# mLSTM/gdn mixing, cross-attention and mixture-of-experts layer with layer norms

A Trainium2 kernel in Tile, and a series of changes to it. Each change is traced through the code, then its result is given.

The kernel mixes 256 tokens through two recurrent branches, adds cross-attention, and then sends the tokens through 32 experts taken in 16 pairs. Expert weights stream from DRAM in [128, 2048] chunks. `slot_of` deals these chunks in a 20-entry cycle over ring 1 (3 slots), ring 0 (6), the six `SLOTS2` tags and ring 3 (5), and `prefetch` queues them in reading order, ahead of use. Each pair but the last reads `gu` of its first expert, `dn` of the expert before it (after pair 0), `gu` of its second expert and `dn` of its first, and matmuls add the results into four PSUM banks `acc`. Once, at pair `OVERFLOW_AT`, `overflow` runs a `tc.If` block that repeats the experts for tokens beyond 64 slots. Tile orders accesses by tile and slot, while `nc.ordered` keeps GpSimd and the tensor engine in program order during the pairs.

## The inputs

The reference program's inputs, by name, type and shape:

~~~text
x: float32 [1, 256, 1024]
mem: float32 [1, 256, 1024]
w_in: float32 [1, 1024, 3600]
mlstm_b_i: float32 [1, 4]
mlstm_b_f: float32 [1, 4]
mlstm_norm_w: float32 [1, 512]
gdn_conv_w: float32 [1, 4, 1536]
gdn_a_log: float32 [1, 4]
gdn_dt_bias: float32 [1, 4]
gdn_norm_w: float32 [1, 128]
w_out: float32 [1, 1024, 1024]
ln1_g: float32 [1, 1024]
ln1_b: float32 [1, 1024]
xa_wq: float32 [1, 1024, 1024]
xa_wk: float32 [1, 1024, 1024]
xa_wv: float32 [1, 1024, 1024]
xa_wo: float32 [1, 1024, 1024]
ln2_g: float32 [1, 1024]
ln2_b: float32 [1, 1024]
router_w: float32 [1, 1024, 32]
router_b: float32 [1, 32]
exp_w_gu: float32 [1, 32, 1024, 2048]
exp_b_gu: float32 [1, 32, 2048]
exp_w_down: float32 [1, 32, 1024, 1024]
exp_b_down: float32 [1, 32, 1024]
ln3_g: float32 [1, 1024]
ln3_b: float32 [1, 1024]
~~~

## The kernel

This version passes the check below. Parts that the changes do not touch are left out, as marked.

~~~python
import math
from contextlib import ExitStack
import concourse.bass as bass
import concourse.tile as tile
from concourse import mybir
from concourse.masks import make_identity
from concourse._compat import with_exitstack
F32 = mybir.dt.float32
F32R = mybir.dt.float32r
BF16 = mybir.dt.bfloat16
I32 = mybir.dt.int32
U32 = mybir.dt.uint32
AF = mybir.ActivationFunctionType
ALU = mybir.AluOpType
AX = mybir.AxisListType
P = 128
D = 1024
KT = 8
T = 256
NH = 4
NE = 32
SLOTS = 64
ALPHA = 2.0 ** 0.25
LN_EPS = 1e-5
NORM_EPS = 1e-6
BIG = 1.0e30
OFF = 10000.0
RSQRT_MAGIC = 1597463007.0
C_MLQ, C_MLK, C_MLV, C_MLO = 0, 256, 512, 1024
C_IF, C_GQ, C_GK, C_GV, C_GZ, C_BA = 1536, 1544, 2056, 2568, 3080, 3592
ORDER = "gk0 mv0 gk1 mk0 mq0 gq0 gv0 mo0 mv1 gv1 gz0 gq1 mo1 gz1"
N_WARM3 = 5
RINGS = (6, 3, 6, 5)
WARM = 10
EARLY = 3
OVERFLOW_AT = 11
SLOTS2 = ("mth", "mtl", "kTh", "kTl", "vmh", "vml")
class Lanes:
    def __init__(self):
        self.now, self.lanes = 0.0, []
    def add(self, gen, delay=0.0):
        self.lanes.append([self.now + delay, gen])
    def run(self, main):
        blocked = None
        while True:
            lane = next((l for l in self.lanes if l[0] <= self.now), None)
            if lane is not None:
                self.step(lane)
            elif blocked is None or blocked():
                blocked = None
                try:
                    got = next(main)
                except StopIteration:
                    return
                if callable(got):
                    blocked = got
                else:
                    self.now += got
            else:
                self.now = min(l[0] for l in self.lanes)
    def step(self, lane):
        try:
            busy, later = next(lane[1])
            self.now += busy
            lane[0] = self.now + later
        except StopIteration:
            self.lanes.remove(lane)
    def drain(self):
        while self.lanes:
            lane = min(self.lanes, key=lambda l: l[0])
            self.now = max(self.now, lane[0])
            self.step(lane)
class Engines:
    def __init__(self, tc):
        self.tc, self.nc, self.ordered = tc, tc.nc, set()
    def __getattr__(self, n):
        e = getattr(self.nc, n)
        return InOrder(self.tc, e) if n in self.ordered else e
class InOrder:
    def __init__(self, tc, eng):
        self.tc, self.eng = tc, eng
    def __getattr__(self, n):
        f = getattr(self.eng, n)
        return lambda *a, **k: self.tc.keep_in_program_order(f(*a, **k))
@with_exitstack
def kernel_body(
    ctx: ExitStack,
    tc: tile.TileContext,
    x, x_t, mem_t, w_in, small, mlstm_norm_w, gdn_norm_w, w_out, ln1_g, ln1_b, xa_wq, xa_wk, xa_wv, xa_wo, ln2_g, ln2_b, ln2_c,
    router_w, router_b, exp_w_gu, exp_b_gu, exp_w_down, exp_b_down, ln3_g, ln3_b,
    out,
    dbg=None,
    n_experts=NE,
    slots=SLOTS,
):
    nc = Engines(tc)
    nc.ordered = {"gpsimd"}
    dbg = dbg or {}
    cst = ctx.enter_context(tc.tile_pool(name="cst", bufs=1, side="left"))
    psp = ctx.enter_context(tc.tile_pool(name="psp", bufs=1, space=bass.MemoryType.PSUM))
    def psum(name):
        return psp.tile([P, 512], F32, tag="tr", name=name, bufs=2)
    def tap(name, ap, sl):
        if name in dbg:
            nc.sync.dma_start(dbg[name][sl], ap)
    ident = cst.tile([P, P], F32, tag="ident", name="ident")
    make_identity(nc, ident)
    rings = [ctx.enter_context(tc.tile_pool(name="ring0", bufs=RINGS[0], side="left"))]
    taken2 = []
    def chunk(name, r=0):
        if r == 2:
            taken2.append(name)
            return at([P, 2048], SLOTS2[(len(taken2) - 1) % 6], name=name)
        return rings[r].tile([P, 2048], F32, tag=f"w{r}", name=name)
    com = ctx.enter_context(tc.tile_pool(name="com", bufs=1, side="left"))
    cw_s = ExitStack()
    cw = cw_s.enter_context(tc.tile_pool(name="cw", bufs=1, side="left"))
    mix_s = ExitStack()
    mix = mix_s.enter_context(tc.tile_pool(name="mix", bufs=1, side="right"))
    def ct(shape, tag, dtype=F32, name=None, bufs=None):
        return com.tile(shape, dtype, tag=tag, name=name or tag, bufs=bufs)
    def wt(shape, tag, dtype=F32, name=None, bufs=None):
        return cw.tile(shape, dtype, tag=tag, name=name or tag, bufs=bufs)
    def ft(shape, tag, dtype=F32, name=None, bufs=None):
        return mix.tile(shape, dtype, tag=tag, name=name or tag, bufs=bufs)
# ... lines 126 to 129 left out
    xs = (ct([P, KT, T], "xth", F32R), ct([P, KT, T], "xtl", F32R))
    xt_in = chunk("xt_in").rearrange("p (k t) -> p k t", k=KT)
    for q in range(4):
        nc.sync.dma_start(xt_in[:, 2 * q:2 * q + 2, :], x_t[q * 256:q * 256 + 256, :].rearrange("(k p) t -> p k t", p=P))
    sml = ft([P, 178], "sml")
    junk0 = ft([P, 1], "junk0")
# ... lines 136 to 147 left out
    class Block:
        def __init__(self, src, c0, name, then=None, rows=None):
            self.src, self.c0, self.name, self.then, self.rows = src, c0, name, then, rows
        def load(self):
            if self.rows is not None:
                self.tv = chunk(self.name).rearrange("p (k c) -> p k c", k=4)
                nc.sync.dma_start(self.tv, self.src[0, self.rows * 512:self.rows * 512 + 512, self.c0:self.c0 + 512]
                                  .rearrange("(k p) c -> p k c", p=P))
                self.parts = [None, None]
                return
            self.tv = chunk(self.name).rearrange("p (k c) -> p k c", k=KT)
            for ks in [slice(k, k + 2) for k in (0, 2, 4, 6)] if self.name == "gk0" else (slice(0, KT),):
                nc.sync.dma_start(self.tv[:, ks, :],
                                  self.src[0, ks.start * P:ks.stop * P, self.c0:self.c0 + 256].rearrange("(k p) c -> p k c", p=P))
            if self.then is not None:
                self.then()
            self.parts = [None, None]
        def split(self, hf):
# ... lines 166 to 170 left out
            for ks in (slice(0, 2), slice(2, 4)) if self.name == "gk0" else (slice(0, 4),):
                src = self.tv[:, hf * 4:hf * 4 + 4][:, ks] if self.rows is None else self.tv[:, :, hf * 256:hf * 256 + 256]
                i = nc.scalar.activation(hi[:, ks], src, AF.Copy)
                j = eng.tensor_sub(lo[:, ks], src, hi[:, ks])
                if self.name == "gk0":
                    pin(i)
# ... lines 177 to 180 left out
    def products(pieces):
# ... lines 182 to 186 left out
        def ahead(i):
            n = blocks.index(pieces[min(i, len(pieces) - 1)]["blk"])
            while loaded[0] < len(blocks) and loaded[0] <= n + RINGS[0] - 2:
                blocks[loaded[0]].load()
                loaded[0] += 1
            while cut[0] < len(pieces) and cut[0] <= i + (2 if i else 1):
                pieces[cut[0]]["blk"].split(pieces[cut[0]]["part"])
                cut[0] += 1
# ... lines 195 to 225 left out
    def pp(name):
        return psp.tile([P, 512], F32, tag="pp", name=name, bufs=2)
    def sv(name):
        return psp.tile([P, 512], F32, tag="sv", name=name, bufs=4)
    def transpose_split(src, c, xs, bank=psum, qs=(0, 1), later=0.0):
        for q in qs:
            ps = bank("ps_tr")
            pv = ps.rearrange("p (k t) -> p k t", k=4)
            for i in range(4):
                k = q * 4 + i
                nc.tensor.transpose(pv[:, i, :], src[:, k * P:k * P + P], ident)
            nc.scalar.activation(xs[0][:, q * 4:q * 4 + 4, c * P:c * P + P], pv, AF.Copy)
            nc.vector.tensor_sub(xs[1][:, q * 4:q * 4 + 4, c * P:c * P + P], pv,
                                 xs[0][:, q * 4:q * 4 + 4, c * P:c * P + P])
            yield 0.86, later
    def xs_pair(tag="xt"):
        return (ct([P, KT, T], tag + "h", F32R), ct([P, KT, T], tag + "l", F32R))
    def rsqrt(o, a, t):
        nc.vector.tensor_scalar(t.bitcast(I32), a.bitcast(I32), 1, None, ALU.logical_shift_right)
        nc.vector.tensor_scalar(o.bitcast(I32), t.bitcast(I32), -1.0, RSQRT_MAGIC, ALU.mult, ALU.add)
        for _ in range(3):
            nc.vector.tensor_tensor(t, o, o, ALU.mult)
            nc.vector.scalar_tensor_tensor(t, a, -0.5, t, ALU.mult, ALU.mult)
            nc.vector.scalar_tensor_tensor(o, t, 1.5, o, ALU.add, ALU.mult)
    def rsqrt_from(o, a, s, t):
        nc.vector.reciprocal(o, s)
        nc.vector.tensor_tensor(t, o, o, ALU.mult)
        nc.vector.scalar_tensor_tensor(t, a, -0.5, t, ALU.mult, ALU.mult)
        nc.vector.scalar_tensor_tensor(o, t, 1.5, o, ALU.add, ALU.mult)
    def v4(a):
        return a.rearrange("p (h s) -> p h s", h=NH)
    def bc2(m):
        return m.unsqueeze(1).to_broadcast([P, 2, P])
    def bc4(m):
        return m.unsqueeze(1).to_broadcast([P, NH, P])
    done = set()
    def wait(*flags):
        while not all(f in done for f in flags):
            yield 0.0, 0.4
# ... lines 265 to 291 left out
    RA = ft([64, T], "RA")
    RD = ft([64, T], "RD")
    RB = ft([32, T], "RB")
    RC = ft([64, P], "RC")
# ... lines 296 to 390 left out
    def conv_silu(ps, blk, o):
        y = ft([P, T], "cv_y", bufs=2)
        s = ft([P, T], "cv_s", bufs=2)
        nc.scalar.activation(y, ps, AF.Copy, scale=convw[:, 3, blk:blk + 1])
        for sh in range(1, 4):
            nc.vector.scalar_tensor_tensor(y[:, sh:T], ps[:, 0:T - sh], convw[:, 3 - sh, blk:blk + 1], y[:, sh:T],
                                           ALU.mult, ALU.add)
        nc.scalar.activation(s, y, AF.Tanh)
        nc.vector.scalar_tensor_tensor(o, s, 1.0, y, ALU.add, ALU.mult)
# ... lines 400 to 539 left out
    XY = [(ft([P, 2, 2, P], f"X{c}"), ft([P, 2, 2, P], f"Y{c}")) for c in range(2)]
    def solve_start():
        for c in range(2):
            for t in XY[c]:
                yield 0.0, 2.4
                nc.gpsimd.tensor_copy(t.rearrange("p a r s -> p (a r) s"), bc4(ident))
    def solve(c):
        nn = Nm[c]
        X, Y = XY[c]
        def diag(t, lv, pr=None):
            b = 2 ** lv
            n = P // (2 * b)
            v = t[:, 0, 0, :] if pr is None else t[:, 0, pr, :]
            part = list(v.ap[0])
            return bass.AP(tensor=v.tensor, offset=v.offset,
                           ap=[part, [2 * b, n if pr is not None else 2 * n], [2 * P + b, 2], [1, b]])
        def packed(ps, lv):
            return ps.rearrange("p (m two b) -> p m two b", two=2, b=2 ** lv)
# ... lines 558 to 598 left out
    def um(c, h):
        return XY[c][h % 2][:, 1, h // 2, :]
# ... lines 601 to 606 left out
    def head_out(c, po_h, dn, gate, col0, hs, flags):
        k = len(hs)
        ss = ft([P, 4], "ho_s", bufs=2)
        f2 = ft([P, 4], "ho_f", bufs=2)
# ... lines 611 to 687 left out
    def post_mt(dst, sc, flag):
        def lane(ps):
            nc.scalar.activation(dst.rearrange("p j t -> p (j t)"), ps, AF.Copy, scale=sc)
            yield 0.0, 0.6
            done.add(flag)
        return lane
    def post_mv(j):
        def lane(ps):
            for c in range(2):
                nc.scalar.activation(mv[c][:, 2 * j:2 * j + 2, 0:P],
                                     ps[:, c * T:c * T + T].rearrange("p (h d) -> p h d", h=2), AF.Copy)
            yield 0.0, 0.6
            done.add(f"mv{j}")
        return lane
    def post_mo(j):
        def lane(ps):
            js = slice(j * 256, j * 256 + 256)
            nc.gpsimd.tensor_scalar(mnw[:, js], mnw[:, js], 0.5, None, ALU.mult)
            for c in range(2):
                nc.scalar.activation(og[c][:, js], ps[:, c * T:c * T + T], AF.Tanh, scale=0.5)
                nc.vector.scalar_tensor_tensor(og[c][:, js], og[c][:, js], 1.0, mnw[:, js], ALU.add, ALU.mult)
            yield 0.0, 1.0
            done.add(f"mo{j}")
        return lane
# ... lines 712 to 755 left out
    def mixed_transposed(q, flags):
        for c in range(2):
            yield from wait(*[(f, c) for f in flags])
            if not ms:
                ms.append(rings[0].tile([P, KT, T], F32R, tag="w0", name="msh"))
                ms.append(msl)
            yield from transpose_split(mixed[c], c, ms, qs=(q,))
        yield 0.0, 0.6
        done.add(("mixed", q))
# ... lines 765 to 773 left out
    def piece(blk, hf, xs_, feat, after=(), ready=None, bank=pp, js=(0, 1)):
        jobs.append(dict(blk=blk, hf=hf, part=hf, key=blk, xs=xs_, feat=feat, after=after, ready=ready, bank=bank, js=js,
                         fine=False))
    def job(src, c0, name, xs_, feat, post, ready=None, then=None, bank=pp):
        blk = Block(src, c0, name, then)
        piece(blk, 0, xs_, feat, ready=ready, bank=bank)
        piece(blk, 1, xs_, feat, (post,))
# ... lines 781 to 791 left out
    for i, n in enumerate(ORDER.split()):
        c0, feat, post = of_x[n]
        job(w_in, c0 + int(n[2]) * 256, n, lambda: xs, feat, post,
            then=(lambda: nc.sync.dma_start(x2d, x[0].rearrange("(c p) f -> p c f", p=P))) if i == 7 else None)
    def bcast(src, tag):
        t = ct([P, D], tag)
        pin(nc.scalar.dma_start(t, src.to_broadcast([P, D])))
        return t
    def post_res(j, st, cs=(0, 1)):
        def lane(ps):
            js = slice(j * 256, j * 256 + 256)
            for c in cs:
                nc.vector.scalar_tensor_tensor(x_sb[c][:, js], x_sb[c][:, js], ALPHA, ps[:, c * T:c * T + T], ALU.mult, ALU.add)
                nc.vector.bn_stats(st[:, c, j, :], x_sb[c][:, js])
                done.add(("res", id(st), j, c))
            yield 0.0, 0.7 * len(cs)
        return lane
    def layer_norm(c, st, g, b, flag):
# ... lines 810 to 838 left out
    rings.append(ctx.enter_context(tc.tile_pool(name="ring1", bufs=RINGS[1], side="right", reuse_waits="tile")))
    rings.append(None)
    att = ctx.enter_context(tc.tile_pool(name="att", bufs=1, side="right", reuse_waits="tile"))
    def at(shape, tag, dtype=F32, name=None, bufs=None):
        return att.tile(shape, dtype, tag=tag, name=name or tag, bufs=bufs)
# ... lines 844 to 848 left out
    loads += [("dn", e, i) for i in range(4) for e in (n_experts - 2, n_experts - 1)]
    slot_of = [1] * RINGS[1] + [0] * EARLY + [2, 2, 2, 2, 0, 2, 2, 0, 0] + [3] * RINGS[3]
    weights, n_loaded, last_load = {}, [0], []
    def gu_src(e, k):
        return exp_w_gu[0, e, k * P:k * P + P, :]
    def prefetch(n):
        while n_loaded[0] < min(n, len(loads)):
            kind, e, i = loads[n_loaded[0]]
            t = chunk(f"{kind}{e}_{i}", slot_of[n_loaded[0] % len(slot_of)])
            n_loaded[0] += 1
            weights[kind, e, i] = t
            if kind == "gu":
                nc.sync.dma_start(t, gu_src(e, i))
            elif e < n_experts - 2:
                nc.sync.dma_start(t.rearrange("p (k f) -> p k f", k=2),
                                  exp_w_down[0, e, i * 256:i * 256 + 256, :].rearrange("(k p) f -> p k f", p=P))
            else:
                tv = t.rearrange("p (o k f) -> p o k f", o=2, k=KT)
                src = exp_w_down[0, e].rearrange("(k p) (o f) -> p o k f", p=P, o=2)[:, :, :, i * P:i * P + P]
                for ks in (slice(0, 4), slice(4, 8)) if (e, i) == (n_experts - 1, 3) else (slice(0, KT),):
                    for o in range(2):
                        last_load[:] = [nc.sync.dma_start(tv[:, o, ks], src[:, o, ks])]
    jobs = []
    kTm = [at([P, KT, T], t, F32R) for t in ("kTh", "kTl")]
    mem_sb = chunk("mem").rearrange("p (k t) -> p k t", k=KT)
    nc.sync.dma_start(mem_sb, mem_t.rearrange("(k p) t -> p k t", p=P))
    mts = (at([P, KT, T], "mth", F32R), at([P, KT, T], "mtl", F32R))
    vm = [at([P, 2, D], t, F32R) for t in ("vmh", "vml")]
# ... lines 877 to 883 left out
    def x1_transposed():
        for c in range(2):
            yield from wait(("x1", c))
            tap("x1", x_sb[c], slice(c * P, c * P + P))
            if c == 0:
                xs1.extend(xs_pair())
            yield from transpose_split(x_sb[c], c, xs1, later=0.8)
        yield 0.0, 0.6
        done.add("x1t")
    def in_parts(parts, ps):
        nc.scalar.activation(parts[0], ps, AF.Copy)
        nc.vector.tensor_sub(parts[1], ps, parts[0])
    def product_in_parts(o, a, b, start, stop):
        for i, (u, v) in enumerate(((0, 0), (0, 1), (1, 0))):
            nc.tensor.matmul(o, a[u], b[v], start=start and i == 0, stop=stop and i == 2)
    def post_km(j):
        def lane(ps):
            in_parts([a[:, 2 * j:2 * j + 2, :].rearrange("p j t -> p (j t)") for a in kTm], ps)
            yield 0.0, 0.6
            done.add(f"km{j}")
        return lane
    def post_vm(j):
        def lane(ps):
            in_parts([a[:, :, j * 256:j * 256 + 256] for a in vm], ps.rearrange("p (c t) -> p c t", c=2))
            yield 0.0, 0.6
            done.add(f"vm{j}")
        return lane
# ... lines 911 to 967 left out
    for h in range(NH):
        job(xa_wq, h * 256, f"wq{h}", lambda: xs1, True, post_qm(h), lambda: "x1t" in done,
            then=(lambda: prefetch(RINGS[1] + EARLY)) if h == 0 else None)
    st2 = ct([P, 2, 4, 6], "ln_st", name="st2")
    wxo = [[Block(xa_wo, jp * 512, f"wxo{hf}{jp}", rows=hf) for jp in range(2)] for hf in range(2)]
    def piece_xo(hf, j, c=None):
        js = (0, 1) if c is None else (c,)
        ready = (lambda: all(f"o{h}" in done for h in (2 * hf, 2 * hf + 1)))
        jobs.append(dict(blk=wxo[hf][j // 2], hf=hf, part=j % 2, key=("wxo", j), xs=lambda: oth[hf], feat=False,
                         after=(post_res(j, st2, js),) if hf else (), ready=ready, bank=pp if j < 2 else sv, js=js, fine=True))
# ... lines 978 to 983 left out
    def slots_free():
        yield from wait("x1t", "vm0", "vm1", "vm2", "vm3")
        for src, tag in ((ln2_g, "lng"), (ln2_b, "lnb")):
            norm_2.append(ct([P, D], tag))
            nc.sync.dma_start(norm_2[-1], src.to_broadcast([P, D]))
        prefetch(RINGS[1] + EARLY + 2)
        yield from wait("q3")
        for k, tag in ((KT - 2, "xth"), (KT - 1, "xtl")):
            weights["gu", 0, k] = ct([P, 2048], tag, name=f"gu0_{k}")
            nc.sync.dma_start(weights["gu", 0, k], gu_src(0, k))
        yield from wait("s0", "s1", "s2", "s3")
        prefetch(RINGS[1] + EARLY + 4)
        for n, flags in ((5, (("wxo01", 0), ("wxo01", 1))), (7, ("o0", "o1", "o2", "o3")),
                         (8, (("wxo10", 0), ("wxo10", 1))), (9, (("wxo11", 0), ("wxo11", 1)))):
            yield from wait(*flags)
            prefetch(RINGS[1] + EARLY + n)
            if n == 7:
                pin(nc.scalar.activation(junk, eps, AF.Sqrt))
# ... lines 1002 to 1006 left out
    lnc = at([P, 2, KT], "lnc")
    nc.sync.dma_start(rw, router_w[0].rearrange("(k p) e -> p k e", p=P))
    nc.sync.dma_start(lnc, ln2_c)
    nc.sync.dma_start(rb, router_b.to_broadcast([P, NE]))
    iom = at([P, SLOTS], "iom")
    nc.gpsimd.iota(iom, pattern=[[1, SLOTS]], base=int(-OFF), channel_multiplier=0, allow_small_or_imprecise_dtypes=True)
# ... lines 1013 to 1023 left out
    def one_hot(name):
        return at([P, 2, T], "pT", name=name, bufs=2)[:, 0].rearrange("p (c j s) -> p c j s", c=2, j=2)
# ... lines 1026 to 1124 left out
    def keep_warm():
        ps = sv("ps_warm")
        while ("rank", 1) not in done:
            nc.tensor.matmul(ps[:, 0:P], ident, ident, start=True, stop=True)
            yield 0.21, 0.0
    def gather_tile(ps, c, oh, k0, n):
        ohc = oh[:, c].rearrange("p j s -> p (j s)") if len(oh.shape) == 4 else oh[:, c]
        pv = ps.rearrange("p (k s) -> p k s", k=n)
        for k in range(n):
            nc.tensor.matmul(pv[:, k, :], x_sb[c][:, (k0 + k) * P:(k0 + k) * P + P], ohc, start=(c == 0 and k == 0),
                             stop=(c == 1), skip_group_check=True)
# ... lines 1136 to 1143 left out
    rings.append(ctx.enter_context(tc.tile_pool(name="ring3", bufs=RINGS[3], side="left", reuse_waits="tile")))
    moe = ctx.enter_context(tc.tile_pool(name="moe", bufs=1, side="left"))
    def mt(shape, tag, dtype=F32, name=None, bufs=None):
        return moe.tile(shape, dtype, tag=tag, name=name or tag, bufs=bufs)
    prefetch(len(slot_of))
    nc.ordered = {"gpsimd", "tensor", "scalar"}
    lanes.add(keep_warm())
# ... lines 1151 to 1154 left out
    bdn = biases[0:64, 1]
    nc.sync.dma_start(bgf, exp_b_gu[0].rearrange("e (q f) -> (e q) f", f=512))
    for h in range(2):
        nc.sync.dma_start(bdn[h * 32:h * 32 + 32, :], exp_b_down[0, :, h * 512:h * 512 + 512])
    bgh, bgl = (at([P, 512], "pr", F32R, n, bufs=2) for n in ("bgh", "bgl"))
    nc.scalar.activation(bgh, bgf, AF.Copy)
# ... lines 1161 to 1164 left out
    def xe_of(b):
        if b == len(xe_t):
            xe_t.append(ct([P, KT, P], ("lng", "lnb")[b], name="xe"))
        return xe_t[b]
    def slots_of(banks, b):
        for q, ps in enumerate(banks):
            nc.scalar.activation(xe_of(b)[:, q * 4:q * 4 + 4, :], ps.rearrange("p (k s) -> p k s", k=4), AF.Copy)
    slots_of(px0, 0)
    G = at([P, 2, 2, NE], "eq", name="G")
    Gh = at([P, 2, NE], "sums", name="Gh")
    def expert_gates():
        ex = lgs[0]
        gs = mt([P, 2, 1], "gs")
        for c in range(2):
            nc.vector.tensor_scalar(ex[:, c], ex[:, c], v8[:, c, 0:1], None, ALU.subtract)
        nc.scalar.activation(ex, ex, AF.Exp)
        nc.vector.tensor_tensor(ex, ex, sf, ALU.mult)
        nc.vector.tensor_reduce(gs, ex, AX.X, ALU.add)
        nc.vector.reciprocal(gs, gs)
        nc.vector.tensor_tensor(G[:, :, 0, :], ex, gs.to_broadcast([P, 2, NE]), ALU.mult)
        nc.vector.tensor_scalar(Gh, G[:, :, 0, :], 0.5, None, ALU.mult)
        nc.vector.tensor_copy(G[:, :, 1, :], G[:, :, 0, :])
    def counts():
        pcn = psum("ps_cn")
        for c in range(2):
            nc.tensor.matmul(pcn[0:1, 0:NE], ones1, sf[:, c], start=(c == 0), stop=(c == 1))
        cnt = mt([1, 1], "cnt")
        cnt_i = mt([1, 1], "cnt_i", I32)
        nc.vector.tensor_reduce(cnt, pcn[0:1, 0:NE], AX.X, ALU.max)
        nc.vector.tensor_copy(cnt_i, cnt)
        return cnt_i
    acc = []
    def gates_transposed():
        pgt = psum("ps_gt")
        for c in range(2):
            nc.tensor.transpose(pgt[0:64, c * P:c * P + P], G[:, c].rearrange("p a e -> p (a e)"), ident)
        GT = at([P, T], "rw", name="GT")
        nc.vector.tensor_copy(GT[0:64], pgt[0:64, 0:T])
        return GT
    def acc_start():
        acc.extend([sv(f"acc{c}{h}") for h in range(2)] for c in range(2))
        for c in range(2):
            for h in range(2):
                pin(nc.tensor.matmul(acc[c][h], GT[h * 32:h * 32 + 32, c * P:c * P + P], bdn[h * 32:h * 32 + 32, :],
                                     start=True, stop=False, skip_group_check=True))
    def acc_residual():
        for c in range(2):
            for h in range(2):
                nc.tensor.matmul(acc[c][h], idal, x_sb[c][:, h * 512:h * 512 + 512], start=False, stop=False,
                                 skip_group_check=True)
    def gather(p, b):
        oh = one_hot("oh")
        for c in range(2):
            for j in range(2):
                nc.vector.tensor_scalar(oh[:, c, j], iom, rank[:, c, 2 * p + j:2 * p + j + 1], None, ALU.is_equal)
        banks = [psum("ps_x0"), psum("ps_x1")]
        for q in range(2):
            for c in range(2):
                gather_tile(banks[q], c, oh, 4 * q, 4)
        slots_of(banks, b)
    def scatter_weights(rk, gh, gp):
        og_ = one_hot("ohg")
        for c in range(2):
            for j in range(2):
                nc.vector.tensor_scalar(og_[:, c, j], iom, rk[c][j], gh[c][j], ALU.is_equal, ALU.mult)
        ps = psum("ps_gp")
        for c in range(2):
            nc.tensor.transpose(ps[:, c * P:c * P + P], og_[:, c].rearrange("p a s -> p (a s)"), ident)
        nc.vector.tensor_copy(gp, ps[:, 0:T])
    def weights_of(es, gp):
        return scatter_weights(*([[a[:, c, e:e + 1] for e in es] for c in range(2)] for a in (rank, Gh)), gp)
    act = []
    def gate_up(sel, xe, w, fills={}, in_order=False):
        pgu = [psp.tile([P, 512], F32, tag="pp", name=n, bufs=2) for n in ("ps_glu", "ps_lin")]
        bs = at([P, 2, T], "pT", F32R, "bs", bufs=2)[:, 0]
        nc.scalar.activation(bs.rearrange("p (q s) -> p q s", q=4), sel.unsqueeze(2).to_broadcast([P, 4, 64]), AF.Copy)
        for k in range(KT):
            wk = w(k)
            for i in range(2):
                for h in range(2):
                    c0 = i * 1024 + h * 512
                    first = nc.tensor.matmul(pgu[i][h * 64:h * 64 + 64, :], xe[:, k, :], wk[:, c0:c0 + 512],
                                             start=(k == 0), stop=False, skip_group_check=True)
                    if in_order and k == 0:
                        pin(first)
            if k in fills:
                fills[k]()
        for i in range(2):
            for n, bias in enumerate((bgh, bgl)):
                nc.tensor.matmul(pgu[i], bs[:, i * P:i * P + P], bias, start=False, stop=(n == 1), skip_group_check=True)
        if not act:
            ay = ct([P, 2, D], "xtl", name="ay")
            act.extend((ct([P, 4, 512], "xth", name="glu"), ay[:, 0].rearrange("p (j c s) -> p j c s", j=2, c=4),
                        ay[:, 1].rearrange("p (h f) -> p h f", h=2)))
        gl, th, li = (act[0][:, i, :] for i in range(3))
        nc.vector.tensor_scalar(gl, pgu[0], 7.0, None, ALU.min)
        nc.scalar.activation(th, gl, AF.Tanh, scale=0.851)
        nc.vector.tensor_scalar(li, pgu[1], 7.0, -7.0, ALU.min, ALU.max)
        nc.vector.scalar_tensor_tensor(li, li, 1.0, gl, ALU.add, ALU.mult)
        nc.vector.scalar_tensor_tensor(li, th, 1.0, li, ALU.add, ALU.mult)
    def act_transposed(b):
        ps = psum("ps_at")
        pv = ps.rearrange("p (c s) -> p c s", c=4)
        for c in range(4):
            nc.tensor.transpose(pv[:, c, :], act[0][:, 2, c * P:c * P + P], ident)
        nc.scalar.activation(act[1][:, b], pv, AF.Copy)
    def scatter_pair(gps):
        for c in range(2):
            for h in range(2):
                nc.tensor.matmul(acc[c][h], gps[h][:, c * P:c * P + P], act[2][:, h, :], start=False, stop=False,
                                 skip_group_check=True)
    def rows_of(b, h):
        return slice((h ^ b) * 64, (h ^ b) * 64 + 64)
    def down_rows(b, w, y=None):
        py = psum("ps_y")
        for kt in range(KT):
            f, c = kt // 4, kt % 4
            wk = w(kt // 2) if kt % 2 == 0 else wk
            for h in range(2):
                nc.tensor.matmul(py[rows_of(b, h), :], act[1][:, b, c, f * 64:f * 64 + 64],
                                 wk[:, (kt % 2) * 1024 + h * 512:(kt % 2) * 1024 + h * 512 + 512],
                                 start=(kt == 0), stop=(kt == KT - 1), skip_group_check=True)
        if y is None:
            nc.vector.tensor_copy(act[2][rows_of(b, 0), 0, :], py[rows_of(b, 0), :])
            nc.scalar.activation(act[2][rows_of(b, 1), 1, :], py[rows_of(b, 1), :], AF.Copy)
        else:
            nc.vector.tensor_copy(y, py)
    def w_of(kind, e):
        return lambda i: weights[kind, e, i]
    def gate_up_of(e, **kw):
        gate_up(ident[:, 4 * e:4 * e + 4], xe_t[e // 2 % 2][:, :, e % 2 * 64:e % 2 * 64 + 64], w_of("gu", e), **kw)
    def rows_of_norm3(i):
        for h in range(2):
            ps = psum("ps_gb3")
            nc.tensor.matmul(ps, ident[0:4, 2 * i + h:2 * i + h + 1].to_broadcast([4, P]), act[0][0:4, 3], start=True, stop=True)
            nc.scalar.activation(gb3[:, i, h * 512:h * 512 + 512], ps, AF.Copy)
    last = n_experts - 1
    n_pairs = n_experts // 2
    def overflow(p):
        spare = [chunk(f"ov_w{i}", slot_of[(n_loaded[0] + i) % len(slot_of)]) for i in range(2)]
        for t in spare:
            nc.sync.dma_start(t[0:1, :], gu_src(0, 0)[0:1, :])
        def w_chunk(src, i):
            t = spare[i % 2]
            nc.gpsimd.dma_start(t if len(src.shape) == 2 else t.rearrange("p (k f) -> p k f", k=2), src)
            return t
        cnt_v = nc.values_load(cnt_i, min_val=0, max_val=T)
        with tc.If(cnt_v > SLOTS):
            with tc.For_i(0, n_experts) as e:
                rk0 = mt([P, 2], "ov_rk0")
                gh0 = mt([P, 2], "ov_gh0")
                bs0 = mt([P, 4], "ov_bs0")
                for c in range(2):
                    nc.vector.tensor_copy(rk0[:, c:c + 1], rank[:, c, bass.ds(e, 1)])
                    nc.vector.tensor_copy(gh0[:, c:c + 1], Gh[:, c, bass.ds(e, 1)])
                nc.vector.tensor_copy(bs0, ident[:, bass.ds(e * 4, 4)])
                for rnd in range(1, T // SLOTS):
                    rk_ = mt([P, 2], "ov_rk")
                    nc.vector.tensor_scalar(rk_, rk0, -float(rnd * SLOTS), None, ALU.add)
                    ohr = at([P, 2, SLOTS], "before", name="ov_oh")
                    ps = psum("ps_x")
                    for c in range(2):
                        nc.vector.tensor_scalar(ohr[:, c], iom, rk_[:, c:c + 1], None, ALU.is_equal)
                        gather_tile(ps, c, ohr, 0, KT)
                    xe2 = xe_t[p % 2][:, :, 0:64]
                    nc.scalar.activation(xe2, ps.rearrange("p (k s) -> p k s", k=KT), AF.Copy)
                    gp2 = at([P, T], "rw", name="ov_gp")
                    scatter_weights(*([[a[:, c:c + 1]] * 2 for c in range(2)] for a in (rk_, gh0)), gp2)
                    gate_up(bs0, xe2, lambda k: w_chunk(
                        exp_w_gu[0, bass.ds(e, 1), k * P:k * P + P, :].rearrange("o p f -> (o p) f"), k))
                    act_transposed(0)
                    y2 = act[0][:, 0, :]
                    down_rows(0, lambda i: w_chunk(
                        exp_w_down[0, bass.ds(e, 1), i * 256:i * 256 + 256, :].rearrange("o (k p) f -> p (o k) f", p=P),
                        i), y2)
                    for c in range(2):
                        for h in range(2):
                            nc.tensor.matmul(acc[c][h], gp2[h * 64:h * 64 + 64, c * P:c * P + P], y2[h * 64:h * 64 + 64, :],
                                             start=False, stop=False, skip_group_check=True)
    def weights_half(p, i):
        if i == 0:
            gp = at([P, 2, T], "qT", name="gp")
            gps[:] = [gp[:, j] for j in range(2)]
        weights_of(((2 * p, 2 * p + 1), (2 * p + 1, 2 * p))[i], gps[i])
    gps = []
    nc.ordered = {"gpsimd", "tensor"}
    for p in range(n_pairs):
        a, b = 2 * p, 2 * p + 1
        final = p == n_pairs - 1
        prefetch(24 * (p + 2) - 2 if p != OVERFLOW_AT else 24 * p + 36)
        if p == 1:
            for i, src in enumerate((ln3_g, ln3_b)):
                nc.sync.dma_start(act[0][2 * i:2 * i + 2, 3, :], src[0].rearrange("(h f) -> h f", h=2))
        if final:
            nc.ordered = {"gpsimd", "tensor", "vector", "scalar"}
        gate_up_of(a, in_order=p == 0)
        if p == 0:
            expert_gates()
            cnt_i = counts()
            GT = gates_transposed()
            gate_up_of(b, fills={1: lambda: act_transposed(0)})
            acc_start()
        else:
            down_rows(1, w_of("dn", a - 1))
            act_transposed(0)
            scatter_pair(gps)
        if not final:
            if p:
                gate_up_of(b)
            gather(p + 1, (p + 1) % 2)
            weights_half(p, 0)
            down_rows(0, w_of("dn", a))
            weights_half(p, 1)
            act_transposed(1)
            if p == 0:
                acc_residual()
            if p == OVERFLOW_AT:
                overflow(p)
        else:
            gb3 = rings[0].tile([P, 2, D], F32, tag="w0", name="gb3")
            fills = {}
            for i in range(2):
                fills[2 + i] = lambda i=i: weights_half(p, i)
                fills[4 + i] = lambda i=i: rows_of_norm3(i)
            gate_up_of(b, fills=fills)
    def down_columns(b, i):
        cs = slice(i * P, i * P + P)
        w = weights["dn", last - 1 + b, i].rearrange("p (o k f) -> p o k f", o=2, k=KT)
        rows = [rows_of(b, h) for h in range(2)]
        py = [psum("ps_y"), pp("ps_y")]
        for kt in range(KT):
            f, c = kt // 4, kt % 4
            for h in range(2):
                nc.tensor.matmul(py[h][rows[h], 0:P], act[1][:, b, c, f * 64:f * 64 + 64], w[:, h, kt, :],
                                 start=(kt == 0), stop=(kt == KT - 1), skip_group_check=True)
        nc.vector.tensor_copy(act[2][rows[0], 0, cs], py[0][rows[0], 0:P])
        nc.scalar.activation(act[2][rows[1], 1, cs], py[1][rows[1], 0:P], AF.Copy)
    def scatter_columns(i):
        cs = slice(i * P, i * P + P)
        for h in range(2):
            for c in range(2):
                nc.tensor.matmul(acc[c][h][:, cs], gps[h][:, c * P:c * P + P], act[2][:, h, cs], start=False, stop=(i == 3),
                                 skip_group_check=True)
    def stats_columns(i):
        for h in range(2):
            for c in range(2):
                nc.vector.bn_stats(st3[:, c, i * 2 + h, :], acc[c][h][:, i * P:i * P + P])
    down_columns(0, 0)
    ps = psum("ps_warm")
    for _ in range(N_WARM3):
        nc.tensor.matmul(ps[:, 0:P], ident, ident, start=True, stop=True)
    act_transposed(1)
    down_columns(1, 0)
    down_columns(0, 1)
    scatter_columns(0)
    st3 = act[0][:, 0, 0:96].rearrange("p (c n s) -> p c n s", c=2, n=8)
    mv3 = mt([P, 2, 2], "mv3")
    va3, rs3, rt3, nm3, nr3, sd3 = (mt([P, 2, 1], n) for n in ("va3", "rs3", "rt3", "nm3", "nr3", "sd3"))
    nc.ordered = {"gpsimd", "tensor", "vector", "scalar"}
    nc.scalar.activation(junk, eps, AF.Sqrt)
    stats_columns(0)
    for i in range(1, 4):
        if i > 1:
            down_columns(0, i)
            scatter_columns(i - 1)
            stats_columns(i - 1)
        down_columns(1, i)
    scatter_columns(3)
    stats_columns(3)
    for c in range(2):
        nc.vector.bn_aggr(mv3[:, c, :], st3[:, c].rearrange("p a b -> p (a b)"))
    nc.vector.tensor_scalar(nm3, mv3[:, :, 0:1], -1.0, None, ALU.mult)
    nc.vector.tensor_scalar(va3, mv3[:, :, 1:2], LN_EPS, None, ALU.add)
    o3 = ct([P, 2, D], "xth", name="o3")
    hs = [slice(h * 512, h * 512 + 512) for h in range(2)]
    def store(c, h):
        (nc.sync, nc.scalar)[h].dma_start(out[0, c * P:c * P + P, hs[h]], o3[:, c, hs[h]])
    nc.scalar.activation(sd3, mv3[:, :, 1:2], AF.Sqrt, bias=eps)
    for h in range(2):
        nc.scalar.activation(o3[:, 0, hs[h]], acc[0][h], AF.Identity, bias=nm3[:, 0])
        nc.gpsimd.tensor_tensor(o3[:, 0, hs[h]], o3[:, 0, hs[h]], gb3[:, 0, hs[h]], ALU.mult)
    nc.vector.scalar_tensor_tensor(o3[:, 1, hs[0]], acc[1][0], mv3[:, 1, 0:1], gb3[:, 0, hs[0]], ALU.subtract, ALU.mult)
    rsqrt_from(rs3, va3, sd3, rt3)
    nc.vector.tensor_tensor(nr3, nm3, rs3, ALU.mult)
    nc.scalar.activation(o3[:, 1, hs[1]], acc[1][1], AF.Identity, bias=nr3[:, 1], scale=rs3[:, 1])
    nc.vector.scalar_tensor_tensor(o3[:, 1, hs[0]], o3[:, 1, hs[0]], rs3[:, 1], gb3[:, 1, hs[0]], ALU.mult, ALU.add)
    store(1, 0)
    nc.vector.scalar_tensor_tensor(o3[:, 0, hs[0]], o3[:, 0, hs[0]], rs3[:, 0], gb3[:, 1, hs[0]], ALU.mult, ALU.add)
    store(0, 0)
    nc.vector.tensor_tensor(o3[:, 1, hs[1]], o3[:, 1, hs[1]], gb3[:, 0, hs[1]], ALU.mult)
    nc.gpsimd.tensor_tensor(o3[:, 1, hs[1]], o3[:, 1, hs[1]], gb3[:, 1, hs[1]], ALU.add)
    nc.vector.scalar_tensor_tensor(o3[:, 0, hs[1]], o3[:, 0, hs[1]], rs3[:, 0], gb3[:, 1, hs[1]], ALU.mult, ALU.add)
    store(0, 1)
    store(1, 1)
_INS = ['x', 'x_t', 'mem_t', 'w_in', 'small', 'mlstm_norm_w', 'gdn_norm_w', 'w_out', 'ln1_g', 'ln1_b', 'xa_wq',
        'xa_wk', 'xa_wv', 'xa_wo', 'ln2_g', 'ln2_b', 'ln2_c', 'router_w', 'router_b', 'exp_w_gu', 'exp_b_gu', 'exp_w_down',
        'exp_b_down', 'ln3_g', 'ln3_b']
_OUTS = [((1, 256, 1024), 'float32')]
# ... lines 1463 to 1477 left out
def kernel(**inputs):
# ... lines 1479 to 1485 left out
    for name, a in _layouts(inputs).items():
        arrays[f"in_{name}_dram"] = a
        args.append(nc.dram_tensor(f"in_{name}_dram", a.shape, _mybir.dt.from_np(a.dtype), kind="ExternalInput").ap())
    for i, (shape, dtype) in enumerate(_OUTS):
        dt = _mybir.dt.from_np(_np.dtype(dtype))
        args.append(nc.dram_tensor(f"out_{i}_dram", shape, dt, kind="ExternalOutput").ap())
    with _tile.TileContext(nc) as tc:
        kernel_body(tc, *args)
    r = _run(nc, [arrays], core_ids=[0])
    got = tuple(r.results[0][f"out_{i}_dram"] for i in range(len(_OUTS)))
    return got[0]
~~~

## The check

Each version is built for the chip and then run in the instruction-level simulator with its race detector on. The run must end, and the outputs must be finite and agree with the reference within bounds. A version can fail by a data race (a PSUM bank conflict among them), a semaphore race, a deadlock, NaN or inf, wrong values, a read of memory that it has not written, or a refusal by the build. The simulator fills memory that was never written with NaN and refuses most reads of bytes that still belong to an earlier tile. Tile gives a tile its slot at its first write; tiles of one tag take their slots in the order in which the code first writes them, while other ready work may be reordered; a deadlock over slots is found when the kernel is built.

## Change 1, to the kernel above

~~~diff
--- before.py
+++ after.py
@@ -1301,11 +1301,9 @@
     last = n_experts - 1
     n_pairs = n_experts // 2
     def overflow(p):
-        spare = [chunk(f"ov_w{i}", slot_of[(n_loaded[0] + i) % len(slot_of)]) for i in range(2)]
-        for t in spare:
-            nc.sync.dma_start(t[0:1, :], gu_src(0, 0)[0:1, :])
-        def w_chunk(src, i):
-            t = spare[i % 2]
+        spare = [slot_of[(n_loaded[0] + i) % len(slot_of)] for i in range(2)]
+        def w_chunk(src, name, i):
+            t = chunk(name, spare[i % 2])
             nc.gpsimd.dma_start(t if len(src.shape) == 2 else t.rearrange("p (k f) -> p k f", k=2), src)
             return t
         cnt_v = nc.values_load(cnt_i, min_val=0, max_val=T)
@@ -1331,12 +1329,12 @@
                     gp2 = at([P, T], "rw", name="ov_gp")
                     scatter_weights(*([[a[:, c:c + 1]] * 2 for c in range(2)] for a in (rk_, gh0)), gp2)
                     gate_up(bs0, xe2, lambda k: w_chunk(
-                        exp_w_gu[0, bass.ds(e, 1), k * P:k * P + P, :].rearrange("o p f -> (o p) f"), k))
+                        exp_w_gu[0, bass.ds(e, 1), k * P:k * P + P, :].rearrange("o p f -> (o p) f"), f"ov_gu{k}", k))
                     act_transposed(0)
                     y2 = act[0][:, 0, :]
                     down_rows(0, lambda i: w_chunk(
                         exp_w_down[0, bass.ds(e, 1), i * 256:i * 256 + 256, :].rearrange("o (k p) f -> p (o k) f", p=P),
-                        i), y2)
+                        f"ov_dn{i}", i), y2)
                     for c in range(2):
                         for h in range(2):
                             nc.tensor.matmul(acc[c][h], gp2[h * 64:h * 64 + 64, c * P:c * P + P], y2[h * 64:h * 64 + 64, :],
~~~

The change makes `w_chunk` call `chunk` for a new ring tile on every weight load inside `overflow`, instead of reusing two `spare` tiles first written before the `tc.If`. Two things are to be checked: whether each new tile's ring slot is released by reads that precede its load, and whether the `prefetch` loads after `overflow` still get slots from that ring.

`prefetch` at pair 11 stops at `24 * p + 36` = 300, so both entries of `spare` come from `slot_of[0]` and `slot_of[1]`, which is ring 1 with three slots. The `tc.If` body traces three rounds of 8 gate-up and 4 down loads, so `w_chunk` opens 36 tiles of tag `w1` and rotates through all three slots. The block is scheduled as one unit with nothing outside interleaved, so all three must be free when it starts.

Chunks 6 and 7 of expert 0 are loaded apart, so the pairs have read 24·8 − 2 + 23·4 = 282 of the 300 loads before the block. The 18 unread loads need 18 slots and the other rings offer 17, so one holds a slot of `w1`: chunk 0 of `gu` 24, load 282 in reading order, at `slot_of[2]`. Its reader, `gate_up_of(24)`, stands behind the block on the ordered tensor engine. The block waits for that slot, and the slot waits for the block.

Loads 300 to 302, queued in pair 12, use `w1` as well and are written behind the 36 tiles, so they get no slot either.

Verdict: it deadlocks.

Result: the version deadlocked.

~~~text
DeadlockException: Deadlock detected!
Tile ov_gu0_6540 (needed by I-6482, BassTileConditionalBlock from kernel.py::1310) is waiting for a slot of tag 'w1' of pool 'ring1' (bufs=3); only 1 of that tag's slots is held (by gu24_0_6056), but this control-flow block can't start until as many are free as its body uses.
Tile dn24_1_6899 (needed by I-6900, InstDMACopy from kernel.py::863) is waiting for a slot of tag 'w0' of pool 'ring0' (bufs=6); all of that tag's slots are held by dn23_0_6260, dn23_3_6266, gu24_1_6058, gu24_2_6060, gu24_3_6062, gu25_0_6268.
Tile gu26_0_6905 (needed by I-6906, InstDMACopy from kernel.py::861) is waiting for a slot of tag 'mth' of pool 'att' (bufs=1); all of that tag's slots are held by gu24_4_6252.
[cut]
~~~

## Change 2, to the kernel above

~~~diff
--- before.py
+++ after.py
@@ -33,7 +33,7 @@
 RINGS = (6, 3, 6, 5)
 WARM = 10
 EARLY = 3
-OVERFLOW_AT = 11
+OVERFLOW_AT = 9
 SLOTS2 = ("mth", "mtl", "kTh", "kTl", "vmh", "vml")
 class Lanes:
     def __init__(self):
@@ -1303,7 +1303,7 @@
     def overflow(p):
         spare = [chunk(f"ov_w{i}", slot_of[(n_loaded[0] + i) % len(slot_of)]) for i in range(2)]
         for t in spare:
-            nc.sync.dma_start(t[0:1, :], gu_src(0, 0)[0:1, :])
+            nc.sync.dma_start(t[:, 0:1], gu_src(0, 0)[:, 0:1])
         def w_chunk(src, i):
             t = spare[i % 2]
             nc.gpsimd.dma_start(t if len(src.shape) == 2 else t.rearrange("p (k f) -> p k f", k=2), src)
~~~

The change runs `overflow` at pair 9 instead of 11, and first writes each `spare` tile through column 0 of all partitions rather than through row 0. Two things are to be checked: whether the slots that `spare` takes there hold only weights already read before `overflow`, and whether `w_chunk` writes every element of `spare` that `gate_up` and `down_rows` read.

At pair 9 `prefetch` stops at 24·9 + 36 = 252, so `spare` takes `slot_of[12]` = 2 and `slot_of[13]` = 0. The cycle has 20 entries for 20 slots, so these two tiles follow loads 232 and 233. In reading order the pairs have consumed 20·8 − 2 + 19·4 = 234 loads before `overflow`. Loads 232 and 233 are the last two, chunks 2 and 3 of `dn` 18, read by `down_rows(0, w_of("dn", a))`. The first spare lands in `vml`, after 77 ring-2 chunks. Load 252, chunk 6 of `gu` 21, then moves to `mth`, held by chunk 0 of the same expert. `gate_up` reads k = 0 before k = 6, so that slot is released in time, and each later ring-2 load likewise takes the slot of a tile read before it.

The column write only claims each tile. Inside the block every gate-up load fills all 128 partitions by 2048 columns of `t`, and every down load fills 2 × 1024 columns of the same partitions. `gate_up` and `down_rows` read at most columns 0 to 2047, after calling `w_chunk` for that chunk, and Tile orders each read behind its load. No unwritten element is read.

Verdict: it passes the check.

Result: the version passed the check.

## Change 3, to the kernel above

~~~diff
--- before.py
+++ after.py
@@ -1351,7 +1351,7 @@
     for p in range(n_pairs):
         a, b = 2 * p, 2 * p + 1
         final = p == n_pairs - 1
-        prefetch(24 * (p + 2) - 2 if p != OVERFLOW_AT else 24 * p + 36)
+        prefetch(24 * (p + 2) - 2)
         if p == 1:
             for i, src in enumerate((ln3_g, ln3_b)):
                 nc.sync.dma_start(act[0][2 * i:2 * i + 2, 3, :], src[0].rearrange("(h f) -> h f", h=2))
~~~

The change drops the special case in the `prefetch` call, so that pair `OVERFLOW_AT` queues weight loads up to `24 * (p + 2) - 2` like the other pairs. Two things are to be checked: whether the slots that `spare` takes are released by reads preceding `overflow`, and whether no load queued ahead of `overflow` needs a slot released only by reads after it.

At pair 11 `prefetch` now runs to 24·13 − 2 = 310, so `spare` takes `slot_of[10]` = 0 and `slot_of[11]` = 2. By then 94 ring-2 chunks have been taken, and `SLOTS2[94 % 6]` is `vmh`, last given to load 291. Pairs 0 to 11 read 24·8 − 2 + 23·4 = 282 loads before `overflow`. In reading order pair 12 reads eight `gu` 24 chunks as loads 282 to 289, then `dn` 23 from load 290, so `vmh` holds chunk 1 of `dn` 23.

That chunk is read by `down_rows(1, w_of("dn", a - 1))` in pair 12, behind the `tc.If` block on the ordered tensor engine. The block's `w_chunk` writes come after the first write of `spare[1]`, which needs `vmh`. So the spare waits for a read that waits for the block, and the block waits for the spare.

Of the loads queued ahead, 300 and 301 reuse slots of `dn` 22, already read. Loads 302 to 309 need the slots of loads 282 to 289, read only in pair 12. Three of them, 303 to 305, stand before `spare[0]` in tag `w0`, so that spare is stuck too.

Verdict: it deadlocks.

Result: the version deadlocked.

~~~text
DeadlockException: Deadlock detected!
Tile dn24_0_6284 (needed by I-6285, InstDMACopy from kernel.py::863) is waiting for a slot of tag 'w1' of pool 'ring1' (bufs=3); all of that tag's slots are held by gu24_0_6056, gu25_6_6280, gu25_7_6282.
Tile dn24_1_6286 (needed by I-6287, InstDMACopy from kernel.py::863) is waiting for a slot of tag 'w0' of pool 'ring0' (bufs=6); all of that tag's slots are held by dn23_0_6260, dn23_3_6266, gu24_1_6058, gu24_2_6060, gu24_3_6062, gu25_0_6268.
Tile gu26_0_6292 (needed by I-6293, InstDMACopy from kernel.py::861) is waiting for a slot of tag 'mth' of pool 'att' (bufs=1); all of that tag's slots are held by gu24_4_6252.
Tile gu26_1_6294 (needed by I-6295, InstDMACopy from kernel.py::861) is waiting for a slot of tag 'mtl' of pool 'att' (bufs=1); all of that tag's slots are held by gu24_5_6254.
[cut]
~~~
